# A change to a kernel

A Trainium2 kernel in raw Bass. Each change is traced through the code before it is run; then its result is given, and at the end why.

## The inputs

From the reference program:

~~~python
D_MODEL = 1024
BATCH = 1
SEQ = 1024
DEPTH = 1
CHUNK = 64
MEM_LEN = 256
D_MIX = D_MODEL
D_A = D_MIX // 2
A_GROUPS = 4
A_CH = D_A // A_GROUPS
A_BLOCK = 128
D_B = D_MIX - D_A
B_HEADS = 8
B_HEAD_DIM = D_B // B_HEADS
B_LEFT_CHUNKS = 8
B_BAND = (B_LEFT_CHUNKS + 1) * CHUNK
REL_CLIP = 128
X_HEADS = 4
X_HEAD_DIM = D_MODEL // X_HEADS
PEER_HEADS = 8
PEER_KEYS = 128
PEER_EXPERTS = PEER_KEYS * PEER_KEYS
PEER_D_KEY = 256
PEER_HALF = PEER_D_KEY // 2
PEER_TOPK = 16
PEER_TOKEN_BLOCK = 128
N_IN = 2 * D_A + 3 * D_B
DN_ALPHA = (2.0 * DEPTH) ** 0.25
DN_BETA = (8.0 * DEPTH) ** -0.25
LN_EPS = 1e-5
kernel_name = "hybrid_gmlp_chunkattn_peer_deepnorm"
_drawn_inputs = setup_inputs
def setup_inputs(seed: int = 0) -> dict:
    key = jax.random.key(seed)
    ks = jax.random.split(key, 32)
    f32 = jnp.float32
    nrm = lambda k, shp, sc: jax.random.normal(k, shp, f32) * sc
    gain = lambda k, shp: 1.0 + 0.05 * jax.random.normal(k, shp, f32)
    L = DEPTH
    return {
        "x": nrm(ks[0], (BATCH, SEQ, D_MODEL), 1.0),
        "mem": nrm(ks[1], (BATCH, MEM_LEN, D_MODEL), 1.0),
        "ln_in_g": gain(ks[2], (D_MODEL,)),
        "ln_in_b": nrm(ks[3], (D_MODEL,), 0.05),
        "w_in": nrm(ks[4], (L, D_MODEL, N_IN), D_MODEL ** -0.5),
        "gate_ln_g": gain(ks[5], (L, D_A)),
        "gate_ln_b": nrm(ks[6], (L, D_A), 0.05),
        "w_sp": nrm(ks[7], (L, A_GROUPS, A_BLOCK, A_BLOCK), A_BLOCK ** -0.5),
        "b_sp": gain(ks[8], (L, A_GROUPS, A_BLOCK)),
        "rel_bias": nrm(ks[9], (L, B_HEADS, 2 * REL_CLIP + 1), 0.1),
        "w_out": nrm(ks[10], (L, D_MIX, D_MODEL), DN_BETA * D_MIX ** -0.5),
        "ln1_g": gain(ks[11], (L, D_MODEL)),
        "ln1_b": nrm(ks[12], (L, D_MODEL), 0.05),
        "w_xq": nrm(ks[13], (L, D_MODEL, D_MODEL), D_MODEL ** -0.5),
        "w_xk": nrm(ks[14], (L, D_MODEL, D_MODEL), D_MODEL ** -0.5),
        "w_xv": nrm(ks[15], (L, D_MODEL, D_MODEL), DN_BETA * D_MODEL ** -0.5),
        "w_xo": nrm(ks[16], (L, D_MODEL, D_MODEL), DN_BETA * D_MODEL ** -0.5),
        "ln2_g": gain(ks[17], (L, D_MODEL)),
        "ln2_b": nrm(ks[18], (L, D_MODEL), 0.05),
        "w_pq": nrm(ks[19], (L, D_MODEL, PEER_HEADS * PEER_D_KEY), D_MODEL ** -0.5),
        "sub_keys": nrm(ks[20], (L, PEER_HEADS, 2, PEER_KEYS, PEER_HALF), PEER_HALF ** -0.5),
        "expert_u": nrm(ks[21], (L, PEER_EXPERTS, D_MODEL), D_MODEL ** -0.5),
        "expert_v": nrm(ks[22], (L, PEER_EXPERTS, D_MODEL), DN_BETA),
        "ln3_g": gain(ks[23], (L, D_MODEL)),
        "ln3_b": nrm(ks[24], (L, D_MODEL), 0.05),
    }
def setup_inputs(seed=0):
    import zlib
    import numpy as np
    out = dict(_drawn_inputs(seed))
    spreads = {}
    factors = {'rel_bias': 4.103}
    for name, (base, spread) in spreads.items():
        noise = np.random.default_rng([zlib.crc32(name.encode()), seed]).standard_normal(out[name].shape)
        drawn = base * np.exp(spread * noise) if base else spread * noise
        out[name] = __import__('jax').numpy.asarray(drawn.astype(out[name].dtype))
    for name, factor in factors.items():
        out[name] = (out[name] * factor).astype(out[name].dtype)
    return out
~~~

## The kernel

This version passes the check below. Parts that the changes do not touch are left out, as marked.

~~~python
from contextlib import ExitStack
import concourse.bass as bass
from concourse import mybir
F32 = mybir.dt.float32
F32R = mybir.dt.float32r
BF16 = mybir.dt.bfloat16
U32 = mybir.dt.uint32
ACT = mybir.ActivationFunctionType
ALU = mybir.AluOpType
AX = mybir.AxisListType
P = 128
D = 1024
T = 1024
KT = D // P
TT = T // P
HALF = 512
# ... lines 17 to 20 left out
B_HEADS = 8
B_HD = D_B // B_HEADS
BAND = 8 * CHUNK
SPAN = BAND + P
REL = 128
EXT = SPAN + P
MEM = 256
MT = MEM // P
X_HEADS = 4
X_HD = D // X_HEADS
PH = 8
# ... lines 32 to 38 left out
LOWEST = -3.4e38
def layer_program(nc, x, mem, ln_in_g, ln_in_b, w_in, gate_ln_g, gate_ln_b, w_sp, b_sp, rel_bias, w_out,
                  ln1_g, ln1_b, w_xq, w_xk, w_xv, w_xo, ln2_g, ln2_b, w_pq, sub_keys, expert_u,
                  expert_v, ln3_g, ln3_b, out):
    top = ExitStack()
    def dram(name, shape):
        return nc.dram_tensor(name, shape, F32, kind="Internal").ap()
    h0_d = dram("h0_d", [T, D])
    h1_d = dram("h1_d", [T, D])
    h2_d = dram("h2_d", [T, D])
    u_d = dram("u_d", [T, D_A])
    v_d = dram("v_d", [T, D_A])
    vb_d = dram("vb_d", [T, D_B])
    qb_d = dram("qb_d", [D_B, T])
# ... lines 53 to 58 stand in the diff
    stage_sems = []
    def sem(name):
        stage_sems.append(nc.alloc_semaphore(name=name))
        return stage_sems[-1]
    def free_sems():
        nc.clear_and_free_semaphores(stage_sems)
        nc.all_engine_barrier()
        stage_sems.clear()
    def local(stage):
        def sb(name, shape, dt=F32):
            return stage.enter_context(nc.sbuf_tensor(name, shape, dt))
        def pb(name, cols):
            return stage.enter_context(nc.psum_tensor(name, [P, cols], F32))
        return sb, pb
    def spread(vec):
        return bass.AP(vec.tensor, vec.offset, [[0, P], [1, vec.shape[-1]]])
    def three(pe, ps, l_hi, l_lo, r_hi, r_lo, first, last):
        pe.matmul(ps, l_hi, r_hi, start=first, stop=False)
        pe.matmul(ps, l_hi, r_lo, start=False, stop=False)
        return pe.matmul(ps, l_lo, r_hi, start=False, stop=last)
    with top:
        tsb, _ = local(top)
        ident = tsb("ident", [P, P])
# ... lines 82 to 84 left out
        aT_hi = [early_sb("aT_early_hi", [P, KT, HALF], F32R), late_hi]
        aT_lo = [early_sb("aT_early_lo", [P, KT, HALF], F32R), late_lo]
        def aT_tile(aT, j, first=0, n=KT):
            return aT[j // 4][:, first:first + n, j % 4 * P:(j % 4 + 1) * P]
# ... lines 89 to 91 left out
        with ExitStack() as stage:
            sb, pb = local(stage)
            ext = sb("ext", [B_HEADS, EXT])
            rel = sb("rel", [B_HEADS, 2 * REL + 1])
            with nc.Block() as block:
                @block.gpsimd
                def _(pool):
                    pool.memset(ident[:], 0.0).then_inc(ident_done, 1)
# ... lines 100 to 114 left out
        class RowNorm:
# ... lines 116 to 125 left out
            def load(self, sp):
                sp.dma_start(self.g_sb[:], spread(self.gain)).then_inc(self.gb_in, 16)
                sp.dma_start(self.b_sb[:], spread(self.bias)).then_inc(self.gb_in, 16)
# ... lines 129 to 132 left out
            def statistics(self, dve, j, x):
                i = j % 2
                for c in range(2):
                    self.link(dve, dve.bn_stats(self.stats[:, i, c, :], x[:, c * HALF:(c + 1) * HALF]))
                self.link(dve, dve.bn_aggr(self.mv[:, i, :], self.stats[:, i, :, :].rearrange("p a b -> p (a b)")))
                dve.tensor_scalar(self.var[:, i:i + 1], self.mv[:, i, 1:2], EPS, None, ALU.add).then_inc(self.var_done, 1)
            def square_root(self, act, j):
                i = j % 2
                act.wait_ge(self.var_done, j + 1)
                act.activation(self.root[:, i:i + 1], self.var[:, i:i + 1], ACT.Sqrt).then_inc(self.root_done, 1)
            def scale(self, dve, j):
                i = j % 2
                dve.wait_ge(self.root_done, j + 1)
                if j >= 2:
                    dve.wait_ge(self.unit_done, j - 1)
                self.link(dve, dve.reciprocal(self.rstd[:, i:i + 1], self.root[:, i:i + 1]))
                dve.tensor_scalar(self.shift[:, i:i + 1], self.mv[:, i, 0:1], self.rstd[:, i:i + 1], -1.0,
                                  ALU.mult, ALU.mult).then_inc(self.scale_done, 1)
            def normalise(self, act, j, x):
                i = j % 2
                act.wait_ge(self.scale_done, j + 1)
                act.activation(x, x, ACT.Identity, scale=self.rstd[:, i:i + 1], bias=self.shift[:, i:i + 1]).then_inc(self.unit_done, 1)
            def times_gain(self, dve, j, x):
                if j == 0:
                    dve.wait_ge(self.gb_in, 32)
                dve.wait_ge(self.unit_done, j + 1)
                dve.tensor_tensor(x, x, self.g_sb[:], ALU.mult).then_inc(self.gain_done, 1)
            def plus_bias(self, pool, j, x):
                if j == 0:
                    pool.wait_ge(self.gb_in, 32)
                pool.wait_ge(self.gain_done, j + 1)
                pool.tensor_tensor(x, x, self.b_sb[:], ALU.add).then_inc(self.ln_done, 1)
        def norm_stage(tag, gain, bias, resid, dest, weight=None):
            ROWS = TT if weight is None else 4
            TR = 4 if weight is None else 2
            LAG = TR - 1 if weight is None else TR
            w_raw_in = [sem(f"{tag}_w_raw_in{i}") for i in range(4)]
            w_hi_done = sem(f"{tag}_w_hi")
            w_lo_done = [sem(f"{tag}_w_lo{i}") for i in range(2)]
            row_in = [sem(f"{tag}_row_in{i}") for i in range(ROWS)]
            stored = [sem(f"{tag}_stored{i}") for i in range(ROWS)]
            mm_done, sum_done = sem(f"{tag}_mm"), sem(f"{tag}_sum")
            tr_done, hi_done, lo_done = sem(f"{tag}_tr"), sem(f"{tag}_hi"), sem(f"{tag}_lo")
            with ExitStack() as stage:
                sb, pb = local(stage)
                ln = RowNorm(tag, sb, gain, bias)
                row = sb(f"{tag}_row", [P, ROWS, D])
                if weight is not None:
                    w_raw = sb(f"{tag}_w_raw", [P, 4, D])
                    w_hi, w_lo = sb(f"{tag}_whi", [P, KT, D], F32R), sb(f"{tag}_wlo", [P, KT, D], F32R)
                    ps_mm = [pb(f"{tag}_ps_mm{i}", D) for i in range(2)]
                ps_tr = [pb(f"{tag}_ps_tr{i}", D) for i in range(TR)]
                def x(j):
                    return row[:, j % ROWS, :]
                with nc.Block() as block:
                    @block.sync
                    def _(sp):
                        def load_row(j):
                            sp.dma_start(x(j), resid[j * P:(j + 1) * P, :]).then_inc(row_in[j % ROWS], 16)
# ... lines 192 to 223 left out
                        def transposed_hi(j):
                            act.wait_ge(tr_done, j + 1)
                            act.activation(aT_tile(aT_hi, j), ps_tr[j % TR][:].rearrange("p (k t) -> p k t", k=KT),
                                           ACT.Copy).then_inc(hi_done, 1)
# ... lines 228 to 236 left out
                        def transposed_lo(j):
                            dve.wait_ge(hi_done, j + 1)
                            dve.tensor_tensor(aT_tile(aT_lo, j), ps_tr[j % TR][:].rearrange("p (k t) -> p k t", k=KT),
                                              aT_tile(aT_hi, j), ALU.subtract).then_inc(lo_done, 1)
# ... lines 241 to 264 left out
                        def transposes(j):
                            pe.wait_ge(ln.ln_done, j + 1)
                            if j >= TR:
                                pe.wait_ge(lo_done, j - TR + 1)
                            for k in range(KT):
                                last = pe.transpose(ps_tr[j % TR][:, k * P:(k + 1) * P], x(j)[:, k * P:(k + 1) * P], ident[:])
                            last.then_inc(tr_done, 1)
# ... lines 272 to 287 left out
        class Gating:
# ... lines 289 to 348 left out
            def vector_step(self, dve, u):
# ... lines 350 to 358 left out
                if j is not None:
# ... lines 360 to 364 left out
                    dve.tensor_scalar(self.var[:, i:i + 1], self.mv[:, i, 1:2], EPS, None, ALU.add).then_inc(self.var_done, 1)
# ... lines 366 to 371 left out
                    dve.tensor_tensor(self.v_lo[:, i, :], v, self.v_hi[:, i, :], ALU.subtract).then_inc(self.vlo_done, 1)
# ... lines 373 to 401 left out
            def part(self, aT, j):
                return aT_tile(aT, j, 0, A_GROUPS)
            def finish_tensor(self, pe):
                for j in range(TT):
                    pe.wait_ge(self.y_done, A_GROUPS * (j + 1))
                    if j >= 2:
                        pe.wait_ge(self.lo_done, j - 1)
                    for k in range(A_GROUPS):
                        last = pe.transpose(self.ps_y[j % 2][:, k * P:(k + 1) * P], self.y_sb[:, j, k * P:(k + 1) * P], ident[:])
                    last.then_inc(self.tr_done, 1)
            def finish_scalar(self, act):
                for j in range(TT):
                    act.wait_ge(self.tr_done, j + 1)
                    act.activation(self.part(aT_hi, j), self.bank(j), ACT.Copy).then_inc(self.hi_done, 1)
            def finish_vector(self, dve):
# ... lines 417 to 427 stand in the diff
            def by_act(u):
                return blocks[units[u][0]][1] == "gelu"
            def count(u):
                return sum(by_act(n) == by_act(u) for n in range(u + 1))
            def out_of_psum(eng, u):
                eng.wait_ge(act_out if by_act(u) else dve_out, count(u))
            with ExitStack() as stage:
                sb, pb = local(stage)
                raw = sb(f"{tag}_raw", [P, 4, 2, HALF])
                w_hi, w_lo = sb(f"{tag}_whi", [P, 2, KT, HALF], F32R), sb(f"{tag}_wlo", [P, 2, KT, HALF], F32R)
                res = sb(f"{tag}_res", [P, 4, HALF])
                gate = Gating(sb, pb, [(done, 16 * (Gating.FIRST // 4)) for done in stored]) if gated else None
                BANKS = 4 if gated else 8
                ps = [pb(f"{tag}_ps{i}", HALF) for i in range(BANKS)]
                after = range(len(units), len(units) + 3)
                with nc.Block() as block:
                    @block.sync
                    def _(sp):
                        def load(n):
                            b, q = divmod(n, PIECES)
                            if n >= 4:
                                sp.wait_ge(lo_done[n % 2], n // 2 - 1)
                            src = weight[2 * q * P:2 * (q + 1) * P, b * HALF:(b + 1) * HALF].rearrange("(a p) n -> p a n", p=P)
# ... lines 451 to 456 stand in the diff
                            if gated:
                                gate.sync_step(sp, u)
                            dest, kind, _ = blocks[b]
                            if kind == "feat":
                                f, th = divmod(i, 2)
                                to = dest[f * P:(f + 1) * P, th * HALF:(th + 1) * HALF]
                            else:
                                to = dest[i * P:(i + 1) * P, :]
                            out_of_psum(sp, u)
# ... lines 466 to 471 stand in the diff
                            b, q = divmod(n, PIECES)
                            pool.wait_ge(hi_done, n + 1)
                            pool.tensor_tensor(w_lo[:, b % 2, 2 * q:2 * q + 2, :], raw[:, n % 4, :, :],
                                               w_hi[:, b % 2, 2 * q:2 * q + 2, :], ALU.subtract).then_inc(lo_done[0], 1)
                    @block.scalar
                    def _(act):
                        def split(n):
                            b, q = divmod(n, PIECES)
                            act.wait_ge(raw_in[n % 4], 16 * (n // 4 + 1))
                            if b >= 2:
                                act.wait_ge(mm_done, (b - 1) * PER)
                            act.activation(w_hi[:, b % 2, 2 * q:2 * q + 2, :], raw[:, n % 4, :, :], ACT.Copy).then_inc(hi_done, 1)
                        for n in range(PIECES):
                            split(n)
                        for u, (b, i) in enumerate(units):
                            if b + 1 < NB and i % 2 == 0:
                                split((b + 1) * PIECES + i // 2)
                            if by_act(u):
                                act.wait_ge(mm_done, u + 1)
                                if u >= 4:
                                    act.wait_ge(stored[u % 4], 16 * (u // 4))
                                act.activation(res[:, u % 4, :], ps[u % BANKS][:], ACT.Gelu).then_inc(act_out, 1)
# ... lines 494 to 500 left out
                    def _(dve):
                        def split_lo(n):
                            b, q = divmod(n, PIECES)
                            dve.wait_ge(hi_done, n + 1)
                            dve.tensor_tensor(w_lo[:, b % 2, 2 * q:2 * q + 2, :], raw[:, n % 4, :, :],
                                              w_hi[:, b % 2, 2 * q:2 * q + 2, :], ALU.subtract).then_inc(lo_done[1], 1)
                        split_lo(1)
                        split_lo(3)
                        for u, (b, i) in enumerate(units):
                            if b + 1 < NB and i % 4 == 2:
                                split_lo((b + 1) * PIECES + i // 2)
                            if not by_act(u):
                                dve.wait_ge(mm_done, u + 1)
                                if u >= 4:
                                    dve.wait_ge(stored[u % 4], 16 * (u // 4))
                                dve.tensor_scalar(res[:, u % 4, :], ps[u % BANKS][:], blocks[b][2], None, ALU.mult).then_inc(dve_out, 1)
# ... lines 517 to 546 left out
        def attention_stage():
            bias_in, masked = sem("at_bias_in"), sem("at_masked")
            raw_in = [sem(f"at_raw_in{i}") for i in range(2)]
# ... lines 550 to 552 left out
            tr_done, p_hi_done, p_lo_done, pv_done = sem("at_tr"), sem("at_p_hi"), sem("at_p_lo"), sem("at_pv")
            y_hi_done, y_lo_done = sem("at_y_hi"), sem("at_y_lo")
            QF = D_B // P
            NU = TT * B_HEADS
            units = [divmod(u, B_HEADS) for u in range(NU)]
# ... lines 558 to 565 left out
            with ExitStack() as stage:
                sb, pb = local(stage)
                bias = sb("at_bias", [P, B_HEADS, SPAN])
                raw = sb("at_raw", [P, 2, D])
# ... lines 570 to 576 left out
                ps_t = pb("at_ps_t", D)
# ... lines 578 to 594 left out
                with nc.Block() as block:
# ... lines 596 to 645 left out
                    def _(dve):
# ... lines 647 to 652 left out
                        for u in range(NU + 3):
                            if u < NU:
# ... lines 655 to 659 left out
                                src = ps_s[u % 2][:].rearrange("p (a n) -> p a n", a=2)[:, 0:parts, 0:nk // parts]
                                dst = prob[:, u % 3, 0:nk].rearrange("p (a n) -> p a n", a=parts)
                                dve.tensor_tensor_reduce(out=dst, in0=src, in1=backwards(bias[:, hd, 0:nk], parts),
                                                         scale=1.0, scalar=LOWEST, op0=ALU.add, op1=ALU.max,
# ... lines 664 to 676 left out
                            if 2 <= u < NU + 2:
# ... lines 678 to 680 left out
                                dve.tensor_tensor(pT_lo[:, w % 2, 0:nk], ps_t[:, 0:nk], pT_hi[:, w % 2, 0:nk], ALU.subtract).then_inc(p_lo_done, 1)
                            if u >= 4 and u % 2 == 0:
                                pair = (u - 4) // 2
                                dve.wait_ge(y_hi_done, 2 * pair + 2)
                                for half in range(2):
                                    dve.tensor_tensor(aT_cols(aT_lo, pair, half), out_cols(pair, half), aT_cols(aT_hi, pair, half),
                                                      ALU.subtract).then_inc(y_lo_done, 1)
                    @block.tensor
                    def _(pe):
# ... lines 690 to 703 left out
                        def transposes(u):
                            nk = keys(units[u][0])[1]
                            pe.wait_ge(norm_done, u + 1)
                            if u >= 1:
                                pe.wait_ge(p_lo_done, u)
                            for c in range(0, nk, P):
                                last = pe.transpose(ps_t[:, c:c + P], prob[:, u % 3, c:c + P], ident[:])
                            last.then_inc(tr_done, 1)
                        def values(u):
                            n, hd = units[u]
# ... lines 714 to 719 left out
                                pe.wait_ge(sp_lo_v, n // 2 + 1)
                            col = slice(hd * B_HD, (hd + 1) * B_HD)
                            for c in range(0, nk, P):
                                kt = (k0 + c) // P
                                last = three(pe, out_cols(pair, hd % 2), v_hi[:, kt, col], v_lo[:, kt, col],
                                             pT_hi[:, u % 2, c:c + P], pT_lo[:, u % 2, c:c + P], c == 0, c + P == nk)
                            last.then_inc(pv_done, 1)
                        for u in range(NU + 3):
                            if u < NU:
                                scores(u)
                            if 2 <= u < NU + 2:
# ... lines 731 to 826 stand in the diff
            max_done, neg_done, exp_done = sem("xa_max"), sem("xa_neg"), sem("xa_exp")
            tr_done, p_hi_done, p_lo_done, pv_done = sem("xa_tr"), sem("xa_p_hi"), sem("xa_p_lo"), sem("xa_pv")
            rec_done, o_done, ot_done, o_hi_done, o_lo_done = sem("xa_rec"), sem("xa_o"), sem("xa_ot"), sem("xa_o_hi"), sem("xa_o_lo")
            SCALE = float(X_HD) ** -0.5
            HC = X_HD // P
            with ExitStack() as stage:
                sb, pb = local(stage)
                q_raw = sb("xa_q_raw", [P, 2, KT, P])
                q_hi, q_lo = sb("xa_q_hi_sb", [P, 2, KT, P], F32R), sb("xa_q_lo_sb", [P, 2, KT, P], F32R)
                prob = sb("xa_prob", [P, 2, X_HEADS, MEM])
                pT_hi, pT_lo = sb("xa_pT_hi", [P, 2, X_HEADS * MT, P], F32R), sb("xa_pT_lo", [P, 2, X_HEADS * MT, P], F32R)
# ... lines 838 to 840 left out
                ps_s, ps_t, ps_o, ps_ot = pb("xa_ps_s", D), pb("xa_ps_t", D), pb("xa_ps_o", D), pb("xa_ps_ot", D)
                with nc.Block() as block:
                    @block.sync
                    def _(sp):
                        for j in range(TT):
                            if j >= 2:
                                sp.wait_ge(q_lo_done, j - 1)
                            sp.dma_start(q_raw[:, j % 2, :, :], xq_d[:, j * P:(j + 1) * P].rearrange("(k p) t -> p k t", p=P)).then_inc(q_in[j % 2], 16)
                    @block.scalar
                    def _(act):
                        def query_hi(j):
# ... lines 852 to 854 left out
                            act.activation(q_hi[:, j % 2, :, :], q_raw[:, j % 2, :, :], ACT.Copy).then_inc(q_hi_done, 1)
                        def prob_hi(j):
                            act.wait_ge(tr_done, j + 1)
                            if j >= 2:
                                act.wait_ge(pv_done, j - 1)
                            act.activation(pT_hi[:, j % 2, :, :], ps_t[:].rearrange("p (k t) -> p k t", t=P), ACT.Copy).then_inc(p_hi_done, 1)
                        def out_hi(j):
                            act.wait_ge(ot_done, j + 1)
                            act.activation(aT_tile(aT_hi, j), ps_ot[:].rearrange("p (k t) -> p k t", t=P), ACT.Copy).then_inc(o_hi_done, 1)
                        query_hi(0)
                        query_hi(1)
                        for j in range(TT):
                            act.wait_ge(neg_done, j + 1)
                            if j >= 2:
                                act.wait_ge(tr_done, j - 1)
                                act.wait_ge(rec_done, j - 1)
                            for hd in range(X_HEADS):
                                act.activation(prob[:, j % 2, hd, :], ps_s[:, hd * MEM:(hd + 1) * MEM], ACT.Exp, scale=SCALE,
                                               bias=neg[:, j % 2, hd:hd + 1], accum_out=rsum[:, j % 2, hd:hd + 1]).then_inc(exp_done, 1)
# ... lines 874 to 880 left out
                    def _(dve):
                        def query_lo(j):
                            dve.wait_ge(q_hi_done, j + 1)
                            dve.tensor_tensor(q_lo[:, j % 2, :, :], q_raw[:, j % 2, :, :], q_hi[:, j % 2, :, :], ALU.subtract).then_inc(q_lo_done, 1)
                        def out_lo(j):
# ... lines 886 to 913 left out
                    def _(pe):
# ... lines 915 to 933 left out
                        for j in range(TT):
# ... lines 935 to 937 left out
                            for hd in range(X_HEADS):
                                for c in range(MT):
                                    at = (hd * MT + c) * P
# ... lines 941 to 955 left out
        def key_score_stage():
            sk_in, sk_tr, sk_hi, sk_lo = sem("ks_sk_in"), sem("ks_sk_tr"), sem("ks_sk_hi"), sem("ks_sk_lo")
            raw_in = [sem(f"ks_raw_in{i}") for i in range(4)]
            hi_done = sem("ks_hi")
            lo_done = [sem(f"ks_lo{i}") for i in range(2)]
# ... lines 961 to 963 left out
            HP, PIECES, NB = 2 * PH, 4, 4
# ... lines 965 to 978 left out
                        def load(n):
                            b, q = divmod(n, PIECES)
                            if n >= 4:
                                sp.wait_ge(lo_done[n % 2], n // 2 - 1)
                            src = w_pq[2 * q * P:2 * (q + 1) * P, b * HALF:(b + 1) * HALF].rearrange("(a p) n -> p a n", p=P)
                            sp.dma_start(raw[:, n % 4, :, :], src).then_inc(raw_in[n % 4], 16)
# ... lines 985 to 1085 left out
        def expert_stages(gain, bias, resid, dest):
            GT = 4
            DT = TT - GT
# ... lines 1089 to 1181 left out
            with ExitStack() as whole:
# ... lines 1183 to 1266 left out
                with ExitStack() as gating:
# ... lines 1268 to 1492 left out
                                def transposes(e):
                                    pe.wait_ge(raw_in[e % 4], 16 * (e // 4 + 1))
                                    if e >= 2:
                                        pe.wait_ge(uT_lo_done, e - 1)
                                    for k in range(KT):
                                        last = pe.transpose(ps_t[e % 2][:, k * P:(k + 1) * P], u_raw[:, e % 4, k * P:(k + 1) * P], ident[:])
                                    last.then_inc(tr_done, 1)
                                def product(e):
                                    pe.wait_ge(uT_lo_done, e + 1)
                                    if e >= 1:
                                        pe.wait_ge(gelu_done, e)
                                    for k in range(KT):
                                        last = three(pe, ps_h[:], uT_hi[:, e % 3, k, :], uT_lo[:, e % 3, k, :],
                                                     late_hi[:, k, :], late_lo[:, k, :], k == 0, k == KT - 1)
                                    last.then_inc(mm_done, 1)
# ... lines 1508 to 1538 left out
                    with ExitStack() as stage:
# ... lines 1540 to 1544 left out
                        with nc.Block() as block:
# ... lines 1546 to 1583 left out
                            def _(dve):
# ... lines 1585 to 1589 left out
                                for n in range(HOT_GROUPS):
# ... lines 1591 to 1594 left out
                                    for hot, q in ((hot1, 1), (hot2, 2)):
                                        last = dve.tensor_tensor(hot[:, s, :, :], iota[:].unsqueeze(1).broadcast_to([P, HOT_GROUP, P]),
# ... lines 1597 to 1620 left out
                with ExitStack() as stage:
# ... lines 1622 to 1635 left out
                    with nc.Block() as block:
# ... lines 1637 to 1691 left out
                        def _(dve):
# ... lines 1693 to 1706 left out
                            def add(q, t):
# ... lines 1708 to 1710 left out
                                else:
                                    dve.tensor_tensor(acc[:, t, :], acc[:, t, :], ps[t % 2][:], ALU.add).then_inc(added[t % 2], 1)
# ... lines 1713 to 1733 left out
                            for j in range(TT):
                                if j < GT:
                                    dve.wait_ge(sum_g, j + 1)
                                else:
                                    t = j - GT
                                    dve.wait_ge(added[t % 2], 2 * GROUPS)
                                    dve.wait_ge(row_in[t], 16)
# ... lines 1741 to 1748 left out
                        def _(pe):
                            weight_transpose(pe, 2)
                            done = VALS_A + VALS_G
                            for q in range(GROUPS):
# ... lines 1753 to 1757 left out
                                for t in range(DT):
                                    n = 2 * q + t // 2
                                    if n >= 1:
                                        pe.wait_ge(added[t % 2], n)
                                    tok = slice(t * P, (t + 1) * P)
                                    for c in range(2):
                                        col = slice(c * HALF, (c + 1) * HALF)
                                        for x in range(GE):
                                            last = three(pe, ps[t % 2][:, col], a_hi[:, b, x, tok], a_lo[:, b, x, tok],
                                                         v_hi[:, b, x, col], v_lo[:, b, x, col], x == 0, x == GE - 1)
                                    last.then_inc(out_mm[t % 2], 1)
# ... lines 1769 to 1775 stand in the diff
        free_sems()
# ... lines 1777 to 1789 stand in the diff
        free_sems()
        key_score_stage()
        free_sems()
        early_stack.close()
        expert_stages(ln3_g, ln3_b, h2_d, out)
        act_stack.close()
_INS = ["x", "mem", "ln_in_g", "ln_in_b", "w_in", "gate_ln_g", "gate_ln_b", "w_sp", "b_sp", "rel_bias", "w_out",
        "ln1_g", "ln1_b", "w_xq", "w_xk", "w_xv", "w_xo", "ln2_g", "ln2_b", "w_pq", "sub_keys", "expert_u",
        "expert_v", "ln3_g", "ln3_b"]
def kernel(**inputs):
    import numpy as _np
# ... lines 1801 to 1805 left out
    for name in _INS:
        a = _np.asarray(inputs[name])
        if name != "ln_in_g" and name != "ln_in_b":
# ... lines 1809 to 1816 left out
~~~

## The check

Each version is built for the chip and then run in the instruction-level simulator with its race detector on. The run must end, and the outputs must be finite and agree with the reference within bounds. A version can fail by a data race, a semaphore race, a deadlock, NaN or inf, wrong values, a read of memory that it has not written, or a refusal by the build. The simulator fills memory that was never written with NaN and refuses most reads of bytes that still belong to an earlier tile.

## Change 1, to the kernel above

~~~diff
--- before.py
+++ after.py
@@ -53,6 +53,8 @@
     kb_d = dram("kb_d", [D_B, T])
     ext_d = dram("ext_d", [B_HEADS, EXT])
     xq_d = dram("xq_d", [D, T])
+    mk_d = dram("mk_d", [2, P, KT, MEM])
+    mv_d = dram("mv_d", [2, P, MT, D])
     s_d = dram("s_d", [UNITS, P, 2 * KEYS])
     act_d = dram("act_d", [P, P, T // 2])
     gate_d = dram("gate_d", [T // 2 // GBLK, P, P, GBLK])
@@ -417,11 +419,12 @@
                 for j in range(TT):
                     dve.wait_ge(self.hi_done, j + 1)
                     dve.tensor_tensor(self.part(aT_lo, j), self.bank(j), self.part(aT_hi, j), ALU.subtract).then_inc(self.lo_done, 1)
-        def project_stage(tag, weight, blocks, gated=False):
+        def project_stage(tag, weight, blocks, gated=False, memory=()):
             raw_in = [sem(f"{tag}_raw_in{i}") for i in range(4)]
             hi_done, mm_done = sem(f"{tag}_hi"), sem(f"{tag}_mm")
             lo_done = [sem(f"{tag}_lo{i}") for i in range(2)]
             act_out, dve_out = sem(f"{tag}_act_out"), sem(f"{tag}_dve_out")
+            memory_back = sem(f"{tag}_memory_back")
             stored = [sem(f"{tag}_stored{i}") for i in range(4)]
             NB, PIECES, PER = len(blocks), 4, 8
             units = [(b, i) for b in range(NB) for i in range(PER)]
@@ -451,6 +454,8 @@
                             sp.dma_start(raw[:, n % 4, :, :], src).then_inc(raw_in[n % 4], 16)
                         for n in range(PIECES):
                             load(n)
+                        for tile, saved in memory:
+                            sp.dma_start(tile[:].bitcast(F32), saved).then_inc(memory_back, 16)
                         for u, (b, i) in enumerate(units):
                             if b + 1 < NB and i % 2 == 0:
                                 load((b + 1) * PIECES + i // 2)
@@ -466,6 +471,8 @@
                             sp.dma_start(to, res[:, u % 4, :]).then_inc(stored[u % 4], 16)
                         for i in range(4):
                             sp.wait_ge(stored[i], 16 * (len(units) // 4))
+                        if memory:
+                            sp.wait_ge(memory_back, 16 * len(memory))
                     @block.gpsimd
                     def _(pool):
                         for n in range(0, NB * PIECES, 2):
@@ -731,96 +738,208 @@
                                 transposes(u - 2)
                             if u >= 3:
                                 values(u - 3)
-        def memory_stage(mk_hi, mk_lo, mv_hi, mv_lo):
+        def input_stage(gain, bias, resid, dest):
+            ROWS, TR, LAG, PIECES, KEPT = 4, 2, 2, 4, 3
+            row_in = [sem(f"n0_row_in{i}") for i in range(ROWS)]
+            stored = [sem(f"n0_stored{i}") for i in range(ROWS)]
+            tr_done, hi_done, lo_done = sem("n0_tr"), sem("n0_hi"), sem("n0_lo")
             mem_in, mt_tr, mt_hi, mt_lo = sem("me_in"), sem("me_tr"), sem("me_thi"), sem("me_tlo")
             raw_in = [sem(f"me_raw_in{i}") for i in range(4)]
-            hi_done, lo_done, mm_done, out_hi, out_lo = sem("me_hi"), sem("me_lo"), sem("me_mm"), sem("me_out_hi"), sem("me_out_lo")
-            PIECES = 4
+            w_hi_done, w_lo_done, mm_done, out_hi, out_lo = sem("me_hi"), sem("me_lo"), sem("me_mm"), sem("me_out_hi"), sem("me_out_lo")
+            kept = [sem(f"me_kept{i}") for i in range(KEPT)]
             weights = [(w_xk, 0), (w_xk, 1), (w_xv, 0), (w_xv, 1)]
             units = [(b, i) for b in range(4) for i in range(4 if b < 2 else MT)]
+            NU = len(units)
             ends = [4, 8, 8 + MT, 8 + 2 * MT]
             with ExitStack() as stage:
                 sb, pb = local(stage)
+                ln = RowNorm("n0", sb, gain, bias)
+                row = sb("n0_row", [P, ROWS, D])
                 mraw = sb("me_mraw", [P, MT, D])
                 mT_hi, mT_lo = sb("me_mT_hi", [P, KT, MEM], F32R), sb("me_mT_lo", [P, KT, MEM], F32R)
                 raw = sb("me_raw", [P, 4, 2, HALF])
                 w_hi, w_lo = sb("me_whi", [P, 2, KT, HALF], F32R), sb("me_wlo", [P, 2, KT, HALF], F32R)
-                ps_t = pb("me_ps_t", MT * D)
-                ps = [pb(f"me_ps{i}", HALF) for i in range(4)]
-                def target(u, mk, mv):
-                    b, i = units[u]
-                    if b < 2:
-                        return mk[:, b * 4 + i, :], ps[u % 4][:, 0:MEM]
-                    return mv[:, i, (b - 2) * HALF:(b - 1) * HALF], ps[u % 4][:]
+                keep_hi, keep_lo = sb("me_keep_hi", [P, KEPT, HALF], F32R), sb("me_keep_lo", [P, KEPT, HALF], F32R)
+                ps_tr = [pb(f"n0_ps_tr{i}", D) for i in range(TR)]
+                ps_t = pb("me_ps_t", D)
+                ps = [pb(f"me_ps{i}", HALF) for i in range(2)]
+                def x(j):
+                    return row[:, j % ROWS, :]
+                def width(u):
+                    return MEM if units[u][0] < 2 else HALF
                 with nc.Block() as block:
                     @block.sync
                     def _(sp):
-                        sp.dma_start(mraw[:], mem.rearrange("(a p) d -> p a d", p=P)).then_inc(mem_in, 16)
-                        for n in range(4 * PIECES):
+                        def load_row(j):
+                            sp.dma_start(x(j), resid[j * P:(j + 1) * P, :]).then_inc(row_in[j % ROWS], 16)
+                        def load_piece(n):
                             b, q = divmod(n, PIECES)
                             w, c = weights[b]
                             if n >= 4:
-                                sp.wait_ge(lo_done, n - 3)
+                                sp.wait_ge(w_lo_done, n - 3)
                             src = w[2 * q * P:2 * (q + 1) * P, c * HALF:(c + 1) * HALF].rearrange("(a p) n -> p a n", p=P)
                             sp.dma_start(raw[:, n % 4, :, :], src).then_inc(raw_in[n % 4], 16)
+                        def keep(u):
+                            b, i = units[u]
+                            sp.wait_ge(out_lo, u + 1)
+                            for part, tile in ((0, keep_hi), (1, keep_lo)):
+                                to = mk_d[part, :, b * 4 + i, :] if b < 2 else mv_d[part, :, i, (b - 2) * HALF:(b - 1) * HALF]
+                                sp.dma_start(to, tile[:, u % KEPT, 0:width(u)].bitcast(F32)).then_inc(kept[u % KEPT], 16)
+                        load_row(0)
+                        sp.dma_start(mraw[:], mem.rearrange("(a p) d -> p a d", p=P)).then_inc(mem_in, 16)
+                        load_row(1)
+                        ln.load(sp)
+                        for n in range(4):
+                            load_piece(n)
+                        load_row(2)
+                        load_row(3)
+                        for n in range(4, 8):
+                            load_piece(n)
+                        for j in range(TT):
+                            sp.wait_ge(ln.ln_done, j + 1)
+                            sp.dma_start(dest[j * P:(j + 1) * P, :], x(j)).then_inc(stored[j % ROWS], 16)
+                            if 1 <= j and j - 1 + ROWS < TT:
+                                sp.wait_ge(stored[(j - 1) % ROWS], 16 * ((j - 1) // ROWS + 1))
+                                sp.wait_ge(tr_done, j)
+                                load_row(j - 1 + ROWS)
+                            if j >= 1:
+                                keep(j - 1)
+                            if j == 3:
+                                for n in range(8, 12):
+                                    load_piece(n)
+                            if j == 5:
+                                for n in range(12, 16):
+                                    load_piece(n)
+                        for u in range(TT - 1, NU):
+                            keep(u)
+                        for i in range(ROWS):
+                            sp.wait_ge(stored[i], 16 * (TT // ROWS))
+                        for i in range(KEPT):
+                            sp.wait_ge(kept[i], 32 * (NU // KEPT))
                     @block.gpsimd
                     def _(pool):
-                        for n in range(4 * PIECES):
+                        def w_low(n):
                             b, q = divmod(n, PIECES)
-                            pool.wait_ge(hi_done, n + 1)
+                            pool.wait_ge(w_hi_done, n + 1)
                             pool.tensor_tensor(w_lo[:, b % 2, 2 * q:2 * q + 2, :], raw[:, n % 4, :, :],
-                                               w_hi[:, b % 2, 2 * q:2 * q + 2, :], ALU.subtract).then_inc(lo_done, 1)
+                                               w_hi[:, b % 2, 2 * q:2 * q + 2, :], ALU.subtract).then_inc(w_lo_done, 1)
+                        for n in range(8):
+                            w_low(n)
+                        for j in range(TT):
+                            ln.plus_bias(pool, j, x(j))
+                            if j == 3 or j == 4:
+                                w_low(2 * j + 2)
+                                w_low(2 * j + 3)
+                        for n in range(12, 16):
+                            w_low(n)
                     @block.scalar
                     def _(act):
-                        act.wait_ge(mt_tr, 1)
-                        for a in range(MT):
-                            act.activation(mT_hi[:, :, a * P:(a + 1) * P], ps_t[:, a * D:(a + 1) * D].rearrange("p (k m) -> p k m", k=KT),
-                                           ACT.Copy).then_inc(mt_hi, 1)
-                        n = 0
-                        for u, (b, i) in enumerate(units):
-                            while n < min(4 * PIECES, (b + 2) * PIECES):
-                                nb, q = divmod(n, PIECES)
-                                act.wait_ge(raw_in[n % 4], 16 * (n // 4 + 1))
-                                if nb >= 2:
-                                    act.wait_ge(mm_done, ends[nb - 2])
-                                act.activation(w_hi[:, nb % 2, 2 * q:2 * q + 2, :], raw[:, n % 4, :, :], ACT.Copy).then_inc(hi_done, 1)
-                                n += 1
+                        def w_high(n):
+                            b, q = divmod(n, PIECES)
+                            act.wait_ge(raw_in[n % 4], 16 * (n // 4 + 1))
+                            if b >= 2:
+                                act.wait_ge(mm_done, ends[b - 2])
+                            act.activation(w_hi[:, b % 2, 2 * q:2 * q + 2, :], raw[:, n % 4, :, :], ACT.Copy).then_inc(w_hi_done, 1)
+                        def memory_high(a):
+                            act.wait_ge(mt_tr, a + 1)
+                            act.activation(mT_hi[:, :, a * P:(a + 1) * P], ps_t[:].rearrange("p (k m) -> p k m", k=KT), ACT.Copy).then_inc(mt_hi, 1)
+                        def unit_high(u):
                             act.wait_ge(mm_done, u + 1)
-                            to, src = target(u, mk_hi, mv_hi)
-                            act.activation(to, src, ACT.Copy).then_inc(out_hi, 1)
+                            if u >= KEPT:
+                                act.wait_ge(kept[u % KEPT], 32 * (u // KEPT))
+                            act.activation(keep_hi[:, u % KEPT, 0:width(u)], ps[u % 2][:, 0:width(u)], ACT.Copy).then_inc(out_hi, 1)
+                        def transposed_hi(j):
+                            act.wait_ge(tr_done, j + 1)
+                            act.activation(aT_tile(aT_hi, j), ps_tr[j % TR][:].rearrange("p (k t) -> p k t", k=KT), ACT.Copy).then_inc(hi_done, 1)
+                        memory_high(0)
+                        for n in range(4):
+                            w_high(n)
+                        memory_high(1)
+                        for n in range(4, 8):
+                            w_high(n)
+                        for j in range(TT):
+                            ln.square_root(act, j)
+                            ln.normalise(act, j, x(j))
+                            if j >= LAG:
+                                transposed_hi(j - LAG)
+                            unit_high(j)
+                            if j == 3 or j == 4:
+                                w_high(2 * j + 2)
+                                w_high(2 * j + 3)
+                        for n in range(12, 16):
+                            w_high(n)
+                        for j in range(TT - LAG, TT):
+                            transposed_hi(j)
+                            unit_high(j + LAG)
+                        for u in range(TT + LAG, NU):
+                            unit_high(u)
                     @block.vector
                     def _(dve):
-                        for a in range(MT):
+                        def memory_low(a):
                             dve.wait_ge(mt_hi, a + 1)
-                            dve.tensor_tensor(mT_lo[:, :, a * P:(a + 1) * P], ps_t[:, a * D:(a + 1) * D].rearrange("p (k m) -> p k m", k=KT),
+                            dve.tensor_tensor(mT_lo[:, :, a * P:(a + 1) * P], ps_t[:].rearrange("p (k m) -> p k m", k=KT),
                                               mT_hi[:, :, a * P:(a + 1) * P], ALU.subtract).then_inc(mt_lo, 1)
-                        for u in range(len(units)):
+                        def unit_low(u):
                             dve.wait_ge(out_hi, u + 1)
-                            hi, src = target(u, mk_hi, mv_hi)
-                            lo, _ = target(u, mk_lo, mv_lo)
-                            dve.tensor_tensor(lo, src, hi, ALU.subtract).then_inc(out_lo, 1)
+                            dve.tensor_tensor(keep_lo[:, u % KEPT, 0:width(u)], ps[u % 2][:, 0:width(u)],
+                                              keep_hi[:, u % KEPT, 0:width(u)], ALU.subtract).then_inc(out_lo, 1)
+                        def transposed_lo(j):
+                            dve.wait_ge(hi_done, j + 1)
+                            dve.tensor_tensor(aT_tile(aT_lo, j), ps_tr[j % TR][:].rearrange("p (k t) -> p k t", k=KT),
+                                              aT_tile(aT_hi, j), ALU.subtract).then_inc(lo_done, 1)
+                        memory_low(0)
+                        memory_low(1)
+                        for j in range(TT):
+                            dve.wait_ge(row_in[j % ROWS], 16 * (j // ROWS + 1))
+                            ln.statistics(dve, j, x(j))
+                            if j >= 1:
+                                ln.times_gain(dve, j - 1, x(j - 1))
+                            ln.scale(dve, j)
+                            if j >= LAG:
+                                transposed_lo(j - LAG)
+                            unit_low(j)
+                        ln.times_gain(dve, TT - 1, x(TT - 1))
+                        for j in range(TT - LAG, TT):
+                            transposed_lo(j)
+                            unit_low(j + LAG)
+                        for u in range(TT + LAG, NU):
+                            unit_low(u)
                     @block.tensor
                     def _(pe):
+                        def transposes(j):
+                            pe.wait_ge(ln.ln_done, j + 1)
+                            if j >= TR:
+                                pe.wait_ge(lo_done, j - TR + 1)
+                            for k in range(KT):
+                                last = pe.transpose(ps_tr[j % TR][:, k * P:(k + 1) * P], x(j)[:, k * P:(k + 1) * P], ident[:])
+                            last.then_inc(tr_done, 1)
+                        def product(u):
+                            b, i = units[u]
+                            if u >= 2:
+                                pe.wait_ge(out_lo, u - 1)
+                            for k in range(KT):
+                                if i == 0 and k % 2 == 0:
+                                    pe.wait_ge(w_lo_done, b * PIECES + k // 2 + 1)
+                                at = slice(i * P, (i + 1) * P)
+                                if b < 2:
+                                    last = three(pe, ps[u % 2][:, 0:MEM], w_hi[:, b % 2, k, at], w_lo[:, b % 2, k, at],
+                                                 mT_hi[:, k, :], mT_lo[:, k, :], k == 0, k == KT - 1)
+                                else:
+                                    last = three(pe, ps[u % 2][:], mT_hi[:, k, at], mT_lo[:, k, at],
+                                                 w_hi[:, b % 2, k, :], w_lo[:, b % 2, k, :], k == 0, k == KT - 1)
+                            last.then_inc(mm_done, 1)
                         pe.wait_ge(mem_in, 16)
                         for a in range(MT):
+                            if a >= 1:
+                                pe.wait_ge(mt_lo, a)
                             for k in range(KT):
-                                last = pe.transpose(ps_t[:, a * D + k * P:a * D + (k + 1) * P], mraw[:, a, k * P:(k + 1) * P], ident[:])
-                        last.then_inc(mt_tr, 1)
+                                last = pe.transpose(ps_t[:, k * P:(k + 1) * P], mraw[:, a, k * P:(k + 1) * P], ident[:])
+                            last.then_inc(mt_tr, 1)
                         pe.wait_ge(mt_lo, MT)
-                        for u, (b, i) in enumerate(units):
-                            if u >= 4:
-                                pe.wait_ge(out_lo, u - 3)
-                            for k in range(KT):
-                                if i == 0 and k % 2 == 0:
-                                    pe.wait_ge(lo_done, b * PIECES + k // 2 + 1)
-                                at = slice(i * P, (i + 1) * P)
-                                if b < 2:
-                                    last = three(pe, ps[u % 4][:, 0:MEM], w_hi[:, b % 2, k, at], w_lo[:, b % 2, k, at],
-                                                 mT_hi[:, k, :], mT_lo[:, k, :], k == 0, k == KT - 1)
-                                else:
-                                    last = three(pe, ps[u % 4][:], mT_hi[:, k, at], mT_lo[:, k, at],
-                                                 w_hi[:, b % 2, k, :], w_lo[:, b % 2, k, :], k == 0, k == KT - 1)
-                            last.then_inc(mm_done, 1)
+                        for u in range(NU):
+                            product(u)
+                            if 0 <= u - LAG - 1 < TT:
+                                transposes(u - LAG - 1)
         def cross_stage(mk_hi, mk_lo, mv_hi, mv_lo):
             q_in = [sem(f"xa_q_in{i}") for i in range(2)]
             q_hi_done, q_lo_done, s_done = sem("xa_q_hi"), sem("xa_q_lo"), sem("xa_s")
@@ -1769,7 +1888,7 @@
                                     for _ in range(share(VALS_B // 4, ETILES, q * GE + t)):
                                         values(pe, done)
                                         done += 4
-        norm_stage("n0", ln_in_g, ln_in_b, x, h0_d)
+        input_stage(ln_in_g, ln_in_b, x, h0_d)
         free_sems()
         project_stage("pin", w_in, [(u_d, "gelu", 1.0), (v_d, "gelu", 1.0), (qb_d, "feat", float(B_HD) ** -0.5),
                                     (kb_d, "feat", 1.0), (vb_d, "tok", 1.0)], gated=True)
@@ -1777,13 +1896,13 @@
         attention_stage()
         free_sems()
         norm_stage("n1", ln1_g, ln1_b, h0_d, h1_d, weight=w_out)
+        free_sems()
         with ExitStack() as memory:
             msb, _ = local(memory)
             mk_hi, mk_lo = msb("mk_hi", [P, KT, MEM], F32R), msb("mk_lo", [P, KT, MEM], F32R)
             mv_hi, mv_lo = msb("mv_hi", [P, MT, D], F32R), msb("mv_lo", [P, MT, D], F32R)
-            memory_stage(mk_hi, mk_lo, mv_hi, mv_lo)
-            free_sems()
-            project_stage("pxq", w_xq, [(xq_d[0:HALF, :], "feat", 1.0), (xq_d[HALF:D, :], "feat", 1.0)])
+            project_stage("pxq", w_xq, [(xq_d[0:HALF, :], "feat", 1.0), (xq_d[HALF:D, :], "feat", 1.0)],
+                          memory=((mk_hi, mk_d[0]), (mk_lo, mk_d[1]), (mv_hi, mv_d[0]), (mv_lo, mv_d[1])))
             cross_stage(mk_hi, mk_lo, mv_hi, mv_lo)
         free_sems()
         norm_stage("n2", ln2_g, ln2_b, h1_d, h2_d, weight=w_xo)
~~~

### Trace

1. The hunks in order.
 - `mk_d` [2,P,KT,MEM] and `mv_d` [2,P,MT,D] are new DRAM scratch.
 - `project_stage` gains `memory` and `memory_back`, one DMA per pair, and an end wait.
 - `memory_stage` becomes `input_stage`: the n0 row norm plus memory projection, with `keep_hi/keep_lo` of 3 slots, `kept[3]`, `ps_tr` x2, `ps_t`, and `ps` x2.
 - At the calls, `input_stage` replaces n0. `free_sems()` follows n1, and `pxq` refills the four memory tiles.

2. Who writes the scratch before `pxq` reads it? Units number 4+4+2+2 = 12. `keep(u)` writes `mk_d[part, :, b*4+i, :]` for u = 0..7, covering indices 0..7. It writes `mv_d[part, :, i, ...]` for u = 8..11, covering i = 0,1 in both halves. In the loop `keep(j - 1)` covers 0..6 and `range(TT - 1, NU)` covers 7..11. The last wait is `32 * (NU // KEPT)` = 128, and each slot has 4 uses of 2 DMAs of 16, which is 128. All bytes have landed before the stage ends.

3. Could two uses of `kept[0]` mix? `keep(3)` waits `out_lo` 4, which follows `unit_high(3)`, which waited `kept[0]` >= 32. So both DMAs of unit 0 have landed first. The same holds for u = 6 (64) and u = 9 (96). The wait also protects `keep_lo`, since DVE writes it after `out_hi`. Closed.

4. PSUM: `ps_tr` 2x2 banks, `ps_t` 2, `ps` 2x1, total 8. A product has a bank alone, and `start` is at k == 0. Product u waits `out_lo` u-1, so unit u-2 has been read by both engines. The DVE read follows `out_hi`, so ACT and DVE do not meet in the bank. For `ps_t`, a = 1 waits `mt_lo` 1, after both reads of a = 0. `transposes(j)` waits `lo_done` j-1, so the banks of j-2 are free.

5. Space, in KiB per partition: norm gain and bias 8, row 16, mraw 8, mT 16, raw 16, w_hi and w_lo 64, keep 12. That is 140 = 143360 bytes. The four aT tiles are 4 x 16384 = 65536, assuming that late has the shape of early, and ident is 512. The sum is 209408. The Trainium skill's SBUF page leaves about 208 KiB, so about 3400 remain. The norm's statistics tiles need roughly two hundred bytes. The top-level lines 82 to 84 are left out; the printed names give nothing more to add. It fits, narrowly.

6. Startup order. SP loads row 0, mem, row 1, gain and bias, pieces 0..3, rows 2 and 3, then pieces 4..7, where piece 4 needs `w_lo_done` 1. ACT does `memory_high(0)` on `mt_tr` 1, pieces 0..3, then `memory_high(1)`. PE needs `mt_lo` 1 for the second transpose, and DVE does `memory_low(0)` first. Pool does `w_low(0..7)`. Nothing waits backwards.

7. First row trips. PE runs product(0), (1), (2), (3), then transposes(0). SP at j = 1 waits `tr_done` 1. product(3) needs `out_lo` 2, which DVE gives in trip 1. ACT trip 2 takes `transposed_hi(0)`, and product(3) needs nothing from trip 2. Then `keep(0)` is issued, which `unit_high(3)` needs.

8. The middle trip j = 3 looks circular: ACT's `w_high(8)` needs piece 8, which SP loads only after `ln_done` 4, `tr_done` 3 and `keep(2)`. Transposes(2) follows product(5), which needs `out_lo` 4. `unit_high(3)` stands before `w_high(8)`, so DVE finishes `unit_low(3)`. `ln_done` 4 needs `times_gain(3)`, in DVE trip 4 ahead of `scale(4)`. Its statistics need row 4, which was loaded at SP j = 1. `normalise(3)` is already issued. Pool does `plus_bias(3)` before `w_low(8)`. So SP reaches piece 8 with `w_lo_done` 8 already there. No cycle.

9. Trip 4: `unit_high(4)` needs `kept[1]` 32, from `keep(1)` at SP j = 2. `w_high(10)` and `w_high(11)` have their data. Pool does `plus_bias(4)`, `w_low(10)`, `w_low(11)`; gain 5 comes from DVE trip 5, whose row 5 came at SP j = 2. SP j = 4 needs transposes(3), after product(6), needing `out_lo` 5. It then loads row 7. SP j = 5 needs `ln_done` 6 and loads pieces 12..15, with `w_lo_done` 9..12 available.

10. Last trips. `unit_high(6)` needs `kept[0]` 64 from `keep(3)` at SP j = 4. ACT trip 7 needs transposes(5), after product(8), which needs `w_lo_done` 12 and `out_lo` 7. `w_high(12)` needs `mm_done` 8, which `unit_high(7)` has met. `unit_high(8)` needs `kept[2]` 64 from `keep(5)` at SP j = 6 on `ln_done` 7. `transposed_hi(7)` needs product(10), hence `w_lo_done` 16 and `out_lo` 9. Pool gets there after `plus_bias(7)`, whose gain DVE issues right after its loop. Unit 9 needs `keep(6)` at SP j = 7. PE gives transposes for u = 3..10, j = 0..7, and u = 11 is cut by `< TT`. All end.

11. Weight buffers: `w_high(8)` overwrites slot 0 after `mm_done` 4, and `w_high(12)` slot 1 after 8. Pool's low part follows `w_hi_done`. A piece reloads `raw` only after the low part of n-4, whose high part came before. Each `raw_in` has one load in flight.

12. Rows: `load_row(j - 1 + ROWS)` waits for the store of j-1 and `tr_done` j. Store and transposes both wait `ln_done`. RowNorm with two slots: statistics(j+2) comes after `times_gain(j)`, which waited `unit_done`; `scale` waits `unit_done` too. Closed.

13. Refill: does DMA into an F32R tile change values? Both ends are float32 views of the same bytes, so no cast is asked of SP; the DMA page of the Trainium skill ties a cast to GpSimd only. The bytes were already rounded when ACT and DVE wrote `keep`. Four DMAs raise `memory_back` to 64, and only 64 is awaited before the cross stage. With `memory=()` no wait is made. Whether the builder wants an F32R producer for these matmul operands cannot be seen.

14. Semaphores: `free_sems()` after n1 follows the block's end, as at the other calls. Names such as `me_hi` occur once before clearing.

15. Forecast: no ordering fault found. The riskiest new access is piece 8 under ACT's trip 3, closed by `unit_high(j)` standing ahead of `w_high(2 * j + 2)`. Remaining doubt lies in the about 3400 bytes of room and the F32 view refill. A pass is expected.

Verdict before the run: it passes the check (chance of passing: 83 in 100).

### Result

The version passed the check. It also gave the right result on a Trainium2 chip.

## Why change 1 passed

A near version deadlocked:

~~~text
DeadlockException: Deadlock detected!
simulate(): machine quiescent with 11 timeline(s) still parked — deadlock:
  Core 0: DVE waits for ACT, ACT waits for PE, PE waits for DVE.
  Core 0: DVE is stuck at I-525 (TensorTensor, kernel.py:887): n0_hi (Sem113) is 7 and must be >= 8. ACT I-356 (Activation, kernel.py:853) would add 1, but ACT is stuck at it.
  Core 0: ACT is stuck at I-356 (Activation, kernel.py:853): n0_tr (Sem112) is 7 and must be >= 8. PE I-921 (Matmult, kernel.py:912) would add 1, but comes 33 instructions after I-884, where PE is stuck.
[cut]
~~~

From that version to this one:

~~~diff
--- before.py
+++ after.py
@@ -871,5 +871,6 @@
                         for j in range(TT - LAG, TT):
                             transposed_hi(j)
-                        for u in range(TT, NU):
+                            unit_high(j + LAG)
+                        for u in range(TT + LAG, NU):
                             unit_high(u)
                     @block.vector
@@ -901,5 +902,6 @@
                         for j in range(TT - LAG, TT):
                             transposed_lo(j)
-                        for u in range(TT, NU):
+                            unit_low(j + LAG)
+                        for u in range(TT + LAG, NU):
                             unit_low(u)
                     @block.tensor
~~~

The tail of the row loop could most easily have broken. PE runs `transposes(u - LAG - 1)` after `product(u)`, so `transposes(7)` follows `product(10)`. With only two `ps` banks, that product waits `pe.wait_ge(out_lo, u - 1)`, a count of 9, which unit 8's low part supplies. `unit_high(j + LAG)` and `unit_low(j + LAG)` at j = 6 run unit 8 before either engine asks for transpose 7.

The near version ran `transposed_hi(6)`, `transposed_hi(7)` and their low parts first, and only then unit 8. Its message shows exactly this: ACT parked with `n0_tr` at 7 needing 8, DVE with `n0_hi` at 7 needing 8, and PE waiting for DVE. The cut text does not name PE's semaphore. `out_lo`, stuck at 8 and needing 9 at `product(10)`, is the likely one by the code. In the passing version `unit_high(8)` needs `product(8)` and `kept[2]` at 64, and `unit_low(8)` needs only that high part, so neither depends on transpose 7.

The rule comes from the code: each engine's stream meets its waits in program order, so an increment placed behind a wait that depends on it never comes. The message confirms it.

The trace in hindsight. Step 10 came nearest to deciding it: "`transposed_hi(7)` needs product(10), hence `w_lo_done` 16 and `out_lo` 9". It follows `w_lo_done` to Pool but never says that `unit_low(8)`, placed between the two tail transposes, supplies the ninth `out_lo`. That is the line the near version lacked. Step 15 named piece 8 as the riskiest access; its order does hold. Step 5 assumed the shape of the late tiles and left out lines 82 to 84, and estimated the statistics tiles. The pass settles the doubts about room and about refilling the F32R tiles; the chip run gave the right result too."}

To carry over. When rows and matmul units are interleaved across engines, check the drain after the main loop: for each wait there, find which engine's later line supplies the count and whether that line stands behind a wait on the same chain.
